# A change to a kernel

A Trainium2 kernel in raw Bass. Each change is traced through the code before it is run; then its result is given, and at the end why.

## The inputs

From the reference program:

~~~python
D_MODEL = 1024
BATCH = 1
SEQ = 512
DEPTH = 2
N_MIXERS = 2
N_A_LAYERS = (DEPTH + N_MIXERS - 1) // N_MIXERS
N_B_LAYERS = DEPTH // N_MIXERS
D_FF = 4 * D_MODEL
RMS_EPS = 1e-6
ROPE_THETA = 10000.0
N_MOD = 6
D_RNN = 1280
LRU_BLOCKS = 5
LRU_BLOCK = D_RNN // LRU_BLOCKS
CONV_WIDTH = 4
LRU_C = 8.0
N_HEADS = 16
HEAD_DIM = D_MODEL // N_HEADS
KV_DIM = HEAD_DIM
IDX_HEADS = 8
IDX_DIM = 64
TOPK_MAX = 256
Q_BLOCK = 128
B_WIDTHS = (N_HEADS * HEAD_DIM, KV_DIM, KV_DIM, IDX_HEADS * IDX_DIM, IDX_DIM, IDX_HEADS)
B_IN = sum(B_WIDTHS)
B_SPLITS = tuple(int(v) for v in np.cumsum(B_WIDTHS)[:-1])
GRID_W = 64
CTX_LEN = 256
NORM_EPS = 1e-6
GDN_HEADS = 8
GDN_DK = 64
GDN_DV = 64
GDN_CONV = 5
GDN_CHUNK = 64
GDN_QK_W = GDN_HEADS * GDN_DK
GDN_V_W = GDN_HEADS * GDN_DV
MLA_HEADS = 8
MLA_NOPE = 64
MLA_ROPE = 32
MLA_V = 64
MLA_Q_LORA = 256
MLA_KV_LORA = 128
NA_HEADS = 8
NA_DIM = 64
NA_WIN_H = 8
NA_WIN_W = 16
NA_W = NA_HEADS * NA_DIM
GQA_HEADS = 8
GQA_KV_HEADS = 2
def setup_inputs(seed=0):
    out = dict(first_inputs(seed))
    for name, value in second_inputs(seed + 1).items():
        if name != "x":
            out[name + "_2"] = value
    return out
def setup_inputs(seed=0):
    import zlib
    import numpy as np
    out = dict(_drawn_inputs(seed))
    spreads = {}
    factors = {'norm_mix_g': 3.137,
     'norm_ffn_g': 3.414,
     'a_conv_b': 3.861,
     'a_gate_r_b': 8.0,
     'a_gate_i_b': 8.0,
     'b_q_norm_g': 8.0,
     'b_k_norm_g': 8.0,
     'b_mod_2': 6.067,
     'g_pre_mix_2': 5.113,
     'g_post_mix_2': 7.026,
     'g_pre_ffn_2': 4.87,
     'g_post_ffn_2': 21.812,
     'gdn_a_log_2': 3.469,
     'gdn_out_norm_2': 8.0,
     'mla_q_norm_2': 8.0,
     'mla_w_q_up_2': 3.057,
     'mla_kv_norm_2': 8.0,
     'na_rpb_2': 64.0,
     'gqa_q_norm_2': 21.572,
     'gqa_k_norm_2': 8.0}
    for name, (base, spread) in spreads.items():
        noise = np.random.default_rng([zlib.crc32(name.encode()), seed]).standard_normal(out[name].shape)
        drawn = base * np.exp(spread * noise) if base else spread * noise
        out[name] = jnp.asarray(drawn.astype(out[name].dtype))
    for name, factor in factors.items():
        out[name] = (out[name] * factor).astype(out[name].dtype)
    return out
~~~

## The kernel

This version passes the check below. Parts that the changes do not touch are left out, as marked.

~~~python
from contextlib import ExitStack
import numpy as np
import concourse.bass as bass
from concourse import mybir
F32 = mybir.dt.float32
F32R = mybir.dt.float32r
ALU = mybir.AluOpType
ACT = mybir.ActivationFunctionType
AXX = mybir.AxisListType.X
S, C, ST = 512, 256, 768
NEG = -1.0e30
GONE = -3.0e38
PANEL = 32
# ... lines 14 to 20 stand in the diff
    def stat(name, nmt, nkt, mt0=0):
        for m in range(mt0, mt0 + nmt):
# ... lines 23 to 89 left out
def constants():
# ... lines 91 to 106 left out
    lv = []
# ... lines 108 to 114 left out
    col = p % 64
# ... lines 116 to 119 left out
    def axial(rot_dim):
        n = rot_dim // 4
        inv = (np.float32(10000.0) ** (-np.arange(n, dtype=np.float32) / np.float32(n))).astype(np.float32)
        row, cl = (t // 64).astype(np.float32), (t % 64).astype(np.float32)
# ... lines 124 to 140 left out
    def up(self, *events):
        self.n += self.step
        for ev in events:
            self.when[ev] = self.n
        return self.sem, self.step
    def now(self):
        return self.sem, self.n
# ... lines 148 to 153 left out
    def at(self, *event):
        for s in self.all:
            if event in s.when:
                return s.sem, s.when[event]
        assert Stage.counting, (self.name, event)
        return self.pe.sem, 0
# ... lines 160 to 164 left out
        self.load = e.dma_start
    def wait_ge(self, sem, value):
        if value > self.had.get(id(sem), 0):
            self.e.wait_ge(sem, value)
            self.had[id(sem)] = value
# ... lines 170 to 172 left out
        self.mm, self.tr = e.matmul, e.transpose
# ... lines 174 to 180 left out
        self.tt, self.ts, self.cp, self.memset = e.tensor_tensor, e.tensor_scalar, e.tensor_copy, e.memset
# ... lines 182 to 192 left out
def col(x, w=128):
    return slice(x * w, (x + 1) * w)
def par(y):
    return slice(64 * y, 64 * y + 64)
def h3(a):
    return a.rearrange("p (h d) -> p h d", d=64)
def g3(a):
    return a.rearrange("p (h d) -> p h d", d=128)
def two(a, y):
    return a.rearrange("p (x two c) -> p x two c", two=2, c=64)[:, :, y, :]
def bc(a, n):
    return a.unsqueeze(2).broadcast_to([128, a.shape[1], n])
# ... lines 205 to 240 left out
        self.where = {t: i for i, t in enumerate(self.plan) if t is not None}
# ... lines 242 to 257 left out
    def __init__(self, st, jobs, alloc_tiles, d_ada, sems, early=()):
        self.st, self.jobs, self.d_ada, self.sems, self.early = st, jobs, d_ada, sems, early
        self.slots = alloc_tiles(2, 2048)
        self.products = alloc_tiles(1, 1024)[0] if any(len(j[1]) > 1 for j in jobs) else None
# ... lines 262 to 299 left out
def program(nc, d_w, d_ada, d_const, d_rope, d_par, d_cond, d_rpb, d_x, d_ctx, d_out):
    with ExitStack() as es:
        with nc.sbuf_tensor("SB", [128, SBW], F32) as SB:
# ... lines 303 to 307 left out
        def alloc(n):
            a = SB[:, pos[0]:pos[0] + n]
            pos[0] += n
            assert pos[0] <= SBW, pos[0]
            return a
# ... lines 313 to 323 left out
        XREG = SB[:, x0:x0 + 8 * ST]
        spill = nc.dram_tensor("spill", [128, 8 * ST], F32, kind="Internal").ap()
        w0 = pos[0]
        wslot = tiles(NSLOT, PANEL * 128)
# ... lines 328 to 363 left out
        W = Weights(wslot, [sem(f"panel_landed{i}") for i in range(NSLOT)])
# ... lines 365 to 369 left out
        def rounded_tiles(name, n, w, at=None):
# ... lines 371 to 379 left out
        def stage(name, at=arena0):
# ... lines 381 to 392 left out
        GLP = SB[:, kept + 480:kept + 528]
# ... lines 394 to 400 left out
        def modulation(st, jobs, early=()):
# ... lines 402 to 408 left out
        def panels(e, name, k, m, ahead=NSLOT):
            p = W.where[name, k, m] // PANEL
            while W.fetched < min(p + ahead, W.npanel):
                q = W.fetched
                W.fetched += 1
                if q >= NSLOT:
                    for st in stages:
                        for s in (st.pe, st.pool):
                            if ("panel", q - NSLOT) in s.when:
                                e.wait_ge(s.sem, s.when["panel", q - NSLOT])
                e.load(wslot[q % NSLOT], d_w[q, :, :]).then_inc(W.sems[q % NSLOT], 16)
        def linear(e, st, g0, ring, name, mts, nkt, xs, chunks, ready, m=128, each=None, free=0):
# ... lines 421 to 495 left out
        def linear3(e, st, g0, ring, sp, name, mts, ks, xs, chunks, ready, each=None, free=0):
# ... lines 497 to 565 left out
        def inv_rms(e, A, r, lo, n, waits, key, count=1024.0):
# ... lines 567 to 802 left out
        def add_square(v, D, st, acc, t, mt, lo=0, n=S):
# ... lines 804 to 988 left out
        class Attention:
# ... lines 990 to 1008 left out
            def scores(self, s, nk):
                at = self.score_at[s % len(self.score_at)]
                return PSB[:, at:at + nk]
# ... lines 1012 to 1155 left out
            def bank(self, i, c):
                u = self.uses.index((i, c))
                before = self.uses[u - len(self.hbanks)] if u >= len(self.hbanks) else None
                return self.hbanks[u % len(self.hbanks)], before
# ... lines 1160 to 1231 left out
        def squares_act(e, A, st, mt, x, acc, SQ, lo=0, n=S):
# ... lines 1233 to 1573 left out
        def even(m):
# ... lines 1575 to 1688 left out
            def dve(v):
# ... lines 1690 to 1732 left out
                v.cp(GLP[0:64, :], gl2[0:64, :, 0]).then_inc(*D.up())
                v.cp(GLP[64:128, :], gl2[64:128, :, 1]).then_inc(*D.up())
# ... lines 1735 to 1741 left out
        def mla(QKV, GT, MIXb, RAW, AB, mark, spill_landed):
# ... lines 1743 to 1747 left out
            T, rq, rk = tiles(3, S), alloc(ST), alloc(ST)
            QK = [[(XREG[:, a:a + ST], XREG[:, a + ST:a + 2 * ST]) for a in (4 * ST * y, 4 * ST * y + 2 * ST)]
                  for y in range(2)]
            RT = tiles(2, S)
            att = Attention(st, 4, 6,
                            lambda h, b, l, n: [(QK[(h // 2) % 2][h % 2][0][0:96, col(b)],
                                                 QK[(h // 2) % 2][h % 2][1][0:96, (0 if b < 4 else S) + l:(0 if b < 4 else S) + l + n])],
                            lambda h, b, j: VT[(0 if b < 4 else 4) + j][:, h * 64:h * 64 + 64],
                            lambda b: ST if b < 4 else C, lambda h, b: None,
# ... lines 1757 to 1768 stand in the diff
                for c in range(2):
                    if u + c >= 2:
                        e.wait_ge(*st.at("tbank", u + c - 2))
                for k in range(2):
                    t, landed = W.tile("qup", k, h)
                    e.wait_ge(*landed)
                    for c, (lo, n) in enumerate(BOTH):
                        done = [("transposed", u + c)] if k else []
                        e.mm(tb[(u + c) % 2][0:96, 0:n], t[:, 0:96], QD[k][:, lo:lo + n], k == 0, k == 1).then_inc(
                            *P.up(*done, *(W.done("qup", k, h) if c else [])))
                u += 2
                t, landed = W.tile("kvk", 0, h)
                e.wait_ge(*landed)
                for c, (lo, n) in enumerate(BOTH):
                    e.wait_ge(*st.at("tbank", u + c - 2))
                    e.mm(tb[(u + c) % 2][0:64, 0:n], t[:, 0:64], KVD[:, lo:lo + n]).then_inc(
                        *P.up(("transposed", u + c), *(W.done("kvk", 0, h) if c else [])))
# ... lines 1786 to 1790 left out
            def project_act(e, h, u):
                qh, kh = QK[h // 2 % 2][h % 2]
                for dst, rows, key in ((qh, 96, "q"), (kh, 64, "k")):
                    for c, (lo, n) in enumerate(BOTH):
                        e.wait_ge(*st.at("transposed", u))
                        if h >= 4 and key == "q" and c == 0:
                            e.wait_ge(*st.at("score", 12 * (h // 2 - 1) - 1))
# ... lines 1798 to 1886 left out
            def pool(e):
# ... lines 1888 to 1897 left out
                for y in range(2):
                    for hh in range(2):
                        e.cp(QK[y][hh][1][64:96, :], KPE[64:96, :]).then_inc(*G.up(("k_pe", 2 * y + hh)))
# ... lines 1901 to 1919 left out
        def gdn(QKV, qkv0, GT, Ob, at):
# ... lines 1921 to 1923 left out
            O = [Ob[:, b * 512:(b + 1) * 512] for b in range(6)]
            KB, KB1, DECAY = alloc(512), alloc(512), tiles(2, 1024)
            SS = tiles(2, 512)
            VB, KD, U, TQ = (tiles(2, 512) for _ in range(4))
            AT = tiles(2, 1024)
            Yd = tiles(2, 1024)
# ... lines 1930 to 1940 stand in the diff
            decay_in, beta_in, blocks_out, blocks_in, inverse_out, inverse_in = (
                [sem(f"{x}{d}") for d in range(2)] for x in
                ("decay_in", "beta_in", "blocks_out", "blocks_in", "inverse_out", "inverse_in"))
            hg = small(1)
            tok = (4, 5, 0, 1, 2, 3), (5, 4, 3, 2, 1, 0)
            uses = {(0, "kk", 0): 1, (0, "kk", 1): 3}
            def use(*key):
                uses[key] = len(uses) + 2
            def use_front(n, *keys):
# ... lines 1950 to 1983 stand in the diff
            def free(e, *key):
                before = order.get(uses[key] - 8)
                if before:
                    e.wait_ge(*st.at("read", *before))
            def chunk(n):
                s, d = divmod(n, 2)
                c = tok[d][s]
                return d, c, col(c), c * 16 + d * 8
            def chunk_of(tile_, c):
# ... lines 1993 to 2020 stand in the diff
                for y in range(2):
                    e.load(kb(n)[par(y), :], gate_rows[1, u, y * 512:(y + 1) * 512].partition_broadcast(64)).then_inc(beta_in[d], 16)
            def blocks_sp(e, n):
# ... lines 2024 to 2030 stand in the diff
                e.load(BLK[d], blocks[d].rearrange("m b r c -> (m b) (r c)")).then_inc(blocks_in[d], 16)
            def inverse_sp(e, n):
                d = n % 2
                e.wait_ge(*st.at("inverse", n))
                e.load(inverses[d].rearrange("m b r c -> (m b) (r c)"), INV[d]).then_inc(inverse_out[d], 16)
                e.wait_ge(inverse_out[d], 16 * (n // 2 + 1))
                e.wait_ge(*st.at("cleared", n))
                for b in range(8):
                    e.load(g3(DTd[d])[col(b, 16), :, col(b, 16)], inverses[d, :, b].rearrange("m r c -> r m c")).then_inc(inverse_in[d], 16)
            def kk_pe(e, n):
                d, c, cl, j0 = chunk(n)
                for y in range(2):
                    free(e, n, "kk", y)
                e.wait_ge(*st.at("key_beta", n))
                for x in range(4):
                    for y in range(2):
                        e.mm(bank(n, "kk", y)[:, col(x)], KT[x][par(y), cl], kb(n)[par(y), col(x)]).then_inc(*P.up(("kk", n, y)))
            def front_pe(e, i):
                if i == 48:
                    for y in range(2):
                        e.wait_ge(*mst.at("score_read", 42 + y))
                    kk_pe(e, 0)
            def pe(e):
                e.wait_ge(later_landed, 16)
                def kk(n):
                    if n < 12:
                        kk_pe(e, n)
                def kq(n):
                    if n < 12:
                        d, c, cl, j0 = chunk(n)
                        for y in range(2):
                            free(e, n, "kq", y)
                        for x in range(4):
                            for y in range(2):
                                e.mm(bank(n, "kq", y)[:, col(x)], KT[x][par(y), cl], QT[x][par(y), cl]).then_inc(*P.up(("kq", n, y)))
                def tokens(n, i):
                    if n < 12:
                        d, c, cl, j0 = chunk(n)
                        free(e, n, "tok", i)
                        for f in range(4):
                            e.tr(bank(n, "tok", i)[:, col(f)], (KT, VT_)[i][f][:, cl], ident).then_inc(*P.up(("tok_T", n, i)))
                def past(n, i):
                    if 2 <= n < 12:
                        d, c, cl, j0 = chunk(n)
                        e.wait_ge(*st.at("state", n - 2))
                        free(e, n, "vq", i)
                        for x in range(4):
                            e.mm(bank(n, "vq", i)[:, col(x)], (KT, QT)[i][x][:, cl], SS[d][:, col(x)]).then_inc(*P.up(("vq", n, i)))
                def out(b):
                    free(e, "out", b)
                    e.wait_ge(*st.at("o_normed", b))
# ... lines 2082 to 2091 stand in the diff
                    if n == 11:
                        out(5)
                    e.wait_ge(inverse_in[d], 128 * (n // 2 + 1))
                    for y in range(2):
# ... lines 2096 to 2101 stand in the diff
                            e.mm(bank(*key)[:, 0:128], ident, ident)
# ... lines 2103 to 2119 stand in the diff
                                e.wait_ge(*st.at("dt", n, y, lv - 1))
                        for h in range(8):
                            for y in range(2):
                                e.mm(bank(n, "d", y, lv)[par(y), col(h, 64)], g3(DTd[d])[par(y), h, par(y)], g3(Yd[d])[par(y), h, par(y)]).then_inc(
                                    *P.up(("dy", n, y, lv)))
                    def turned(lv):
                        for y in range(2):
                            free(e, n, "t", y, lv)
                            e.wait_ge(*st.at("d", n, 1, lv))
                            for x in range(4):
                                e.tr(bank(n, "t", y, lv)[:, col(x)], DM[g0 + y][:, col(x)], ident).then_inc(*P.up(("dt_T", n, y, lv)))
# ... lines 2131 to 2150 stand in the diff
                        e.wait_ge(*st.at("y", n, y, 6))
                        e.wait_ge(*st.at("dt", n, y, 5))
# ... lines 2153 to 2180 stand in the diff
                e.wait_ge(*st.at("decay_arg", n))
                for x in range(4):
                    j = j0 + 2 * x + y
                    t = dec(n)[:, col(4 * y + x)]
                    e.act(t, t, ACT.Exp, bias=NG[:, j:j + 1]).then_inc(*A.up(("decay", n, y)))
# ... lines 2186 to 2188 left out
            def act(e):
                def decay(n):
                    if n < 12:
# ... lines 2192 to 2198 stand in the diff
                    e.act(squares[b], O[b], ACT.Square).then_inc(*A.up(("o_square", b)))
                def inv_rms_of(b, rr):
                    e.wait_ge(*st.at("o_square_sum", b))
                    e.act(rr, rr, ACT.Ln, scale=1.0 / 64, bias=K["eps"]).then_inc(*A.up())
# ... lines 2203 to 2210 stand in the diff
                    for y in range(2):
                        e.wait_ge(*st.at("dt_T", n, y, 3))
                        e.act(DM[g0 + y], bank(n, "t", y, 3), ACT.Copy).then_inc(*A.up(("d", n, y, 3), ("read", n, "t", y, 3)))
                    r, q = par(1 - d), par(d)
                    for lv in (4, 5):
                        if lv == 5:
                            for y in range(2):
                                e.wait_ge(*st.at("md", n, y, 6))
                                e.act(g3(Y[g0 + y])[r, :, q], h3(bank(n, "y", y, 6)[r, 0:256]), ACT.Copy).then_inc(*A.up(("y", n, y, 6), ("read", n, "y", y, 6)))
                        for y in range(2):
# ... lines 2221 to 2227 stand in the diff
                            square(3)
                    e.wait_ge(*st.at("u_sum", n))
                    if n >= 2:
                        e.wait_ge(*st.at("o_sum", n - 2))
                    e.act(U[d], bank(n, "u"), ACT.Copy).then_inc(*A.up(("u", n), ("read", n, "u")))
                    if n == 10:
                        e.tables(LOG_EXP)
                        inv_rms_of(4, rms[:, 0:32])
                    if n == 11:
                        inv_rms_of(3, rms[:, 32:40])
                square(0)
                inv_rms_of(0, rms[:, 40:48])
            def decay_arg_dve(v, n):
                d, c, cl, j0 = chunk(n)
                v.wait_ge(decay_in[d], 16 * (n // 2 + 1))
                v.tt(g3(dec(n)), g3(dec(n)), K[("negF", "negB")[d]].unsqueeze(1).broadcast_to([128, 8, 128]), ALU.add).then_inc(
                    *D.up(("decay_arg", n)))
                v.wait_ge(beta_in[d], 32 * (n // 2 + 1))
                v.tt(g3(kb(n)), g3(kb(n)), chunk_of(4, c), ALU.mult).then_inc(*D.up(("key_beta", n)))
            def products_dve(v, n, y):
# ... lines 2248 to 2256 stand in the diff
                    decay_arg_dve(v, (i - 40) // 2)
                elif i == 50:
                    products_dve(v, 0, 0)
                    products_dve(v, 0, 1)
            def dve(v):
                v.wait_ge(later_landed, 16)
                def decay_arg(n):
                    if n < 12:
                        decay_arg_dve(v, n)
                def products(n, y):
                    if n < 12:
                        products_dve(v, n, y)
                def past(n):
                    if 2 <= n < 12:
                        d, c, cl, j0 = chunk(n)
                        v.wait_ge(*st.at("vq", n, 0))
                        v.wait_ge(*st.at("o_sum", n - 2))
                        v.tt(h3(U[d]), h3(bank(n, "vq", 0)), bc(BE[:, j0:j0 + 8], 64), ALU.mult).then_inc(*D.up(("past", n), ("read", n, "vq", 0)))
                def carried(n):
                    if 2 <= n < 12:
                        d, c, cl, j0 = chunk(n)
                        v.wait_ge(*st.at("vq", n, 1))
                        v.wait_ge(*st.at("o_added", n - 2))
                        v.tt(h3(TQ[d]), h3(bank(n, "vq", 1)), bc(EG[:, j0:j0 + 8], 64), ALU.mult).then_inc(
                            *D.up(("carried", n), ("read", n, "vq", 1)))
                def scores(n, y):
                    if n < 12:
                        d = n % 2
                        v.wait_ge(*st.at("kq", n, y))
                        if n >= 2:
                            v.wait_ge(*st.at("o_sum", n - 2))
                        av = AT[d].rearrange("p (x two c) -> p x two c", two=2, c=128)[:, :, y, :]
                        v.tt(av, g3(bank(n, "kq", y)), g3(dec(n)[:, y * 512:(y + 1) * 512]), ALU.mult).then_inc(
                            *D.up(("at", n, y), ("read", n, "kq", y)))
                def keys(n):
                    if n < 12:
                        d, c, cl, j0 = chunk(n)
                        v.wait_ge(*st.at("tok_T", n, 0))
                        if n >= 2:
                            v.wait_ge(*st.at("s_sum", n - 2))
                        v.tt(h3(KD[d]), h3(bank(n, "tok", 0)), bc(FT[:, j0:j0 + 8], 64), ALU.mult).then_inc(*D.up(("kd", n), ("read", n, "tok", 0)))
                def values(n):
                    if n < 12:
                        d, c, cl, j0 = chunk(n)
                        v.wait_ge(*st.at("tok_T", n, 1))
                        if n >= 2:
                            v.wait_ge(*st.at("u_sum", n - 2))
                        v.tt(h3(VB[d]), h3(bank(n, "tok", 1)), bc(B[:, j0:j0 + 8], 64), ALU.mult).then_inc(
                            *D.up(("vb", n), ("read", n, "tok", 1), *([("rest", n)] if n < 2 else [])))
                place = {5: 0, 2: 1, 1: 2, 4: 3, 3: 4, 0: 5}
                def sums(b):
                    v.wait_ge(*st.at("o_square", b))
                    at = 8 * place[b]
                    v.red(rms[:, at:at + 8], h3(squares[b]), AXX, ALU.add).then_inc(*D.up(("o_square_sum", b)))
                def normed(b):
                    v.wait_ge(*st.at("o_rms", b if b in (3, 0) else 4))
                    at = 8 * place[b]
                    v.tt(h3(O[b]), h3(O[b]), bc(rms[:, at:at + 8], 64), ALU.mult).then_inc(*D.up(("o_normed", b)))
                def gated(b):
                    v.wait_ge(*st.at("o_T", b))
                    for f in range(4):
                        v.stt(QKV[f][:, col(b)], bank("out", b)[:, col(f)], hg, GT[f][:, col(b)], ALU.mult, ALU.mult).then_inc(
                            *D.up(("read", "out", b)))
                after(v, st)
# ... lines 2321 to 2334 stand in the diff
                        for y in range(2):
                            v.wait_ge(*st.at("md", n, y, lv))
                            if n >= 2 or lv > 4:
                                v.wait_ge(*(st.at("dy", n, y, lv - 1) if lv > 4 else st.at("dy", n - 2, y, 6)))
# ... lines 2339 to 2346 stand in the diff
                            v.tt(t, t, h3(bank(n, "d", y, lv)[par(y), :]), ALU.subtract).then_inc(*D.up(("d", n, y, lv), ("read", n, "d", y, lv)))
                        if lv == 4:
                            past(n + 1)
                        if n == 11 and lv == 4:
                            normed(2)
# ... lines 2352 to 2359 stand in the diff
                        v.wait_ge(*st.at("dt", n, y, 5))
                        v.tt(t_, t_, h3(bank(n, "d", y, 6)[q, 0:256]), ALU.subtract).then_inc(*D.up(("dt", n, y, 6), ("read", n, "d", y, 6)))
                    if n == 10:
                        sums(5), sums(2), sums(1), sums(4)
                    if n == 11:
                        normed(1)
# ... lines 2366 to 2404 stand in the diff
                    e.memset(INV[d], 0.0).then_inc(*G.up())
                    e.wait_ge(*G.now())
                    e.memset(INV[d][:, 0:256:17], 1.0).then_inc(*G.up())
                    e.wait_ge(blocks_in[d], 16 * (n // 2 + 1))
                    for k in range(15, 0, -1) if d == 0 else range(15):
# ... lines 2410 to 2413 left out
                        e.tt(t, a3[:, r, k:k + 1].broadcast_to(shape), x3[:, k:k + 1, c].broadcast_to(shape), ALU.mult).then_inc(*G.up())
                        e.wait_ge(*G.now())
                        e.tt(x3[:, r, c], x3[:, r, c], t, ALU.subtract).then_inc(*G.up(("inverse", n)))
# ... lines 2417 to 2422 stand in the diff
                def inverse(n):
                    if n < 12:
                        inverse_pool(e, n)
# ... lines 2426 to 2443 stand in the diff
            P, A, D, G = st.all
            MIX = [QKV[f] for f in range(4)] + [MIXb[:, (4 + f) * ST:(5 + f) * ST] for f in range(4)]
            Y = tiles(8, ST)
            acc, SQ = alloc(ST), tiles(2, S)
            ring = (0, 1, 2, 3, 4, 5)
            post = Post(st, 0, m, "gqm", 2, Y, acc, SQ, True, True, "ffn2_0")
            def sp(e):
                panels(e, "e_out", 0, 0)
                after(e, st)
                e.load(XREG, spill).then_inc(spill_landed, 16)
                for mt in range(8):
                    panels(e, "e_out", 7, mt)
            def pe(e):
                after(e, st)
                linear(e, st, 0, ring, "e_out", range(8), 8, MIX, BOTH, lambda k, lo: [])
# ... lines 2459 to 2853 left out
        W.fetched = 0
        for st in stages:
# ... lines 2856 to 2878 left out
    up, kv = a["mla_w_q_up_2"][0], a["mla_w_kv_up_2"][0].reshape(128, 8, 128)
# ... lines 2880 to 2935 left out
        for col in range(64):
# ... lines 2937 to 2960 left out
~~~

## The check

Each version is built for the chip and then run in the instruction-level simulator with its race detector on. The run must end, and the outputs must be finite and agree with the reference within bounds. A version can fail by a data race, a semaphore race, a deadlock, NaN or inf, wrong values, a read of memory that it has not written, or a refusal by the build. The simulator fills memory that was never written with NaN and refuses most reads of bytes that still belong to an earlier tile.

## Change 1, to the kernel above

~~~diff
--- before.py
+++ after.py
@@ -14,7 +14,9 @@
 NSLOT = 2
 SBW = 53000
 GROUP = 8
-BUSY = {("y", 4): 4, ("d", 4): 2, ("y", 5): 2, ("d", 5): 4, ("y", 6): 5, ("u", 6): 1}
+BUSY = {("y", 4): lambda n: 0 if 1 <= n < 10 else 4, ("d", 4): lambda n: 1 if 1 <= n < 11 else 5,
+        ("y", 5): lambda n: 2 if n < 11 else 5, ("d", 5): lambda n: 0 if n < 11 else 4,
+        ("y", 6): lambda n: 1 if 1 <= n < 11 else 5, ("u", 6): lambda n: 1}
 FF2 = ((0, 4), (4, 8), (8, 12), (12, 16), (16, 19), (19, 22))
 def weight_plan():
     plan = []
@@ -1757,12 +1759,15 @@
                             lambda p: OUT[p], lambda h: [st.at("q", h, 1), st.at("k", h, 1), st.at("q_turned", h), st.at("k_pe", 3)],
                             u0=10)
             tb = att.tbanks
+            def first_out(tile_):
+                return min(NSLOT, W.where["e_out", 0, 0] // PANEL + 1 - W.where[tile_] // PANEL)
             def sp(e):
                 after(e, st)
                 panels(e, "kvv", 0, 0)
                 for h in range(8):
-                    panels(e, "qup", 1, h)
-                    panels(e, "kvk", 0, h)
+                    panels(e, "qup", 1, h, first_out(("qup", 1, h)))
+                    panels(e, "kvk", 0, h, first_out(("kvk", 0, h)))
+                panels(e, "e_out", 0, 0, 1)
                 gdn_front["sp"](e)
             def project_pe(e, h, u):
                 qh, kh = QK[h // 2 % 2][h % 2]
@@ -1930,11 +1935,17 @@
             Y = [Yd[d][:, y * 512:(y + 1) * 512] for d in range(2) for y in range(2)]
             BLK, INV = ([RX[par(d), i * 256:(i + 1) * 256] for d in range(2)] for i in range(2))
             OUTER = [RX[par(d), 512:576] for d in range(2)]
-            MTd, DMd, DTd = ([XREG[:, i * 2048 + d * 1024:i * 2048 + (d + 1) * 1024] for d in range(2)] for i in range(3))
-            DM, DT, MT = ([a[d][:, y * 512:(y + 1) * 512] for d in range(2) for y in range(2)] for a in (DMd, DTd, MTd))
-            dec = lambda n: DECAY[n % 2]
+            late = W.where["e_out", 0, 0] // PANEL
+            spare = wslot[(late + 1) % NSLOT]
+            MTn, DMd, DTd = ([XREG[:, i * 2048 + d * 1024:i * 2048 + (d + 1) * 1024] for d in range(2)] for i in range(3))
+            MTn = [spare[:, 0:1024]] + MTn
+            DECAY = [spare[:, 1024:2048]] + DECAY
+            DM, DT = ([a[d][:, y * 512:(y + 1) * 512] for d in range(2) for y in range(2)] for a in (DMd, DTd))
+            mt_of = lambda n: MTn[n % 3]
+            dec = lambda n: DECAY[n % 3]
             kb = lambda n: (KB, KB1)[n % 2]
             mst = stages[stages.index(st) - 1]
+            rms_at = alloc(48)
             assert pos[0] <= kept
             blocks = nc.dram_tensor("diagonal_blocks", [2, 8, 8, 16, 16], F32, kind="Internal").ap()
             inverses = nc.dram_tensor("inverse_blocks", [2, 8, 8, 16, 16], F32, kind="Internal").ap()
@@ -1950,34 +1961,44 @@
                 if n < 12:
                     for key in keys:
                         use(n, *key)
+            use_front(1, ("kk", 0), ("kk", 1))
             use_front(0, ("kq", 0), ("kq", 1), ("tok", 0), ("tok", 1))
-            use_front(1, ("kk", 0), ("kk", 1), ("kq", 0), ("kq", 1), ("tok", 0), ("tok", 1))
+            use_front(2, ("kk", 0), ("kk", 1))
             for n in range(12):
                 if n == 11:
                     use("out", 5)
                 use(n, "t", 0, 3), use(n, "t", 1, 3)
-                for kind, lv in (("y", 4), ("d", 4), ("y", 5), ("t", 4), ("d", 5), ("y", 6)):
-                    use(n, kind, 0, lv), use(n, kind, 1, lv)
-                    if 1 <= n < 11 and kind in "yd" and lv == 4:
-                        use(n + 1, "vq", "yd".index(kind))
-                    if n == 11 and (kind, lv) == ("t", 4):
-                        use("out", 4)
-                use_front(n + 2, ("kk", 0), ("kk", 1))
+                if 1 <= n < 10:
+                    use(n - 1, "s"), use(n - 1, "o")
+                use(n, "y", 0, 4), use(n, "y", 1, 4)
+                if 1 <= n < 11:
+                    use(n + 1, "vq", 0)
+                use(n, "d", 0, 4), use(n, "d", 1, 4)
+                use_front(n + 1, ("tok", 0), ("tok", 1))
+                use(n, "y", 0, 5), use(n, "y", 1, 5)
+                use(n, "t", 0, 4), use(n, "t", 1, 4)
+                if n == 11:
+                    use("out", 4)
+                use_front(n + 1, ("kq", 0), ("kq", 1))
+                use(n, "d", 0, 5), use(n, "d", 1, 5)
+                if 1 <= n < 11:
+                    use(n + 1, "vq", 1)
+                use(n, "y", 0, 6), use(n, "y", 1, 6)
+                use_front(n + 3, ("kk", 0), ("kk", 1))
                 use(n, "t", 0, 5), use(n, "t", 1, 5)
                 use(n, "d", 0, 6), use(n, "d", 1, 6)
                 use(n, "u")
-                use_front(n + 2, ("kq", 0), ("kq", 1), ("tok", 0))
-                if n < 10:
+                if n == 9:
                     use(n, "s")
                 if n == 11:
                     use("out", 2), use("out", 1)
-                use(n, "o")
-                use_front(n + 2, ("tok", 1))
+                if n >= 9:
+                    use(n, "o")
             use("out", 3), use("out", 0)
             complete = {5: 2, 4: 3, 2: 8, 1: 9, 3: 10, 0: 11}
-            SQ = [DECAY[i][:, j * 512:(j + 1) * 512] for i in range(2) for j in range(2)]
+            SQ = [dec(10)[:, 0:512], dec(10)[:, 512:1024], KB, KB1]
             squares = {5: SQ[0], 4: SQ[1], 2: SQ[2], 1: SQ[3], 3: SQ[0], 0: SQ[1]}
-            rms = KB[:, 0:48]
+            rms = rms_at
             order = {u: key for key, u in uses.items()}
             def bank(*key):
                 return banks[uses[key] % 8]
@@ -1993,28 +2014,35 @@
                 first = qkv0 + tile_ * ST
                 return SB[:, first:first + 4 * ST].rearrange("p (x t) -> p x t", t=ST)[:, :, col(c)]
             def front_sp(e):
-                panels(e, "e_out", 0, 0)
                 e.wait_ge(rows_out, 32)
                 e.wait_ge(*mst.at("q_turn", 7))
+                e.wait_ge(*mst.at("panel", late - 1))
                 gates_in(e, 0)
-                e.wait_ge(*mst.at("score", 35))
                 gates_in(e, 1)
+                gates_in(e, 2)
                 blocks_sp(e, 0)
                 inverse_sp(e, 0)
             def sp(e):
                 after(e, st)
-                for n in range(12):
-                    if n < 10:
-                        gates_in(e, n + 2)
-                    if n < 11:
-                        blocks_sp(e, n + 1)
-                        inverse_sp(e, n + 1)
+                blocks_sp(e, 1)
+                gates_in(e, 3)
+                inverse_sp(e, 1)
+                blocks_sp(e, 2)
+                for n in range(10):
+                    if n < 8:
+                        gates_in(e, n + 4)
+                    if n < 9:
+                        blocks_sp(e, n + 3)
+                    inverse_sp(e, n + 2)
+                e.wait_ge(*st.at("md", 9, 1, 6))
+                e.wait_ge(*st.at("at", 9, 1))
+                panels(e, "e_out", 0, 0)
             def gates_in(e, n):
                 d, c, cl, j0 = chunk(n)
                 u = 2 * c + d
-                if n >= 2:
-                    e.wait_ge(*st.at("at", n - 2, 1))
-                    e.wait_ge(*st.at("mt", n - 2, 1))
+                if n >= 3:
+                    e.wait_ge(*st.at("at", n - 3, 1))
+                    e.wait_ge(*st.at("mt", n - 3, 1))
                 e.load(dec(n), gate_rows[0, u].partition_broadcast(128)).then_inc(decay_in[d], 16)
                 if n >= 2:
                     e.wait_ge(*st.at("kk", n - 2, 1))
@@ -2024,7 +2052,7 @@
                 d = n % 2
                 e.wait_ge(*st.at("mt", n, 1))
                 for b in range(8):
-                    e.load(blocks[d, :, b].rearrange("m r c -> r m c"), g3(MTd[d])[col(b, 16), :, col(b, 16)]).then_inc(blocks_out[d], 16)
+                    e.load(blocks[d, :, b].rearrange("m r c -> r m c"), g3(mt_of(n))[col(b, 16), :, col(b, 16)]).then_inc(blocks_out[d], 16)
                 e.wait_ge(blocks_out[d], 128 * (n // 2 + 1))
                 if n >= 2:
                     e.wait_ge(*st.at("inverse", n - 2))
@@ -2082,10 +2110,24 @@
                     for f in range(4):
                         e.tr(bank("out", b)[:, col(f)], O[b][:, col(f)], ident).then_inc(*P.up(("o_T", b)))
                 after(e, st)
-                for n in range(2):
-                    if n:
-                        kk(n)
-                    kq(n), tokens(n, 0), tokens(n, 1)
+                def out_of(n):
+                    d = n % 2
+                    free(e, n, "o")
+                    e.wait_ge(*st.at("u", n))
+                    e.wait_ge(*st.at("at", n, 0))
+                    e.wait_ge(*st.at("at", n, 1))
+                    for h in range(8):
+                        e.mm(bank(n, "o")[:, col(h, 64)], AT[d][:, col(h)], U[d][:, col(h, 64)]).then_inc(*P.up(("o_sum", n)))
+                def state(n):
+                    d = n % 2
+                    free(e, n, "s")
+                    e.wait_ge(*st.at("u", n))
+                    e.wait_ge(*st.at("kd", n))
+                    for h in range(8):
+                        e.mm(bank(n, "s")[par(h % 2), col(h // 2, 64)], KD[d][:, col(h, 64)], U[d][:, col(h, 64)]).then_inc(*P.up(("s_sum", n)))
+                kk(1)
+                kq(0), tokens(0, 0), tokens(0, 1)
+                kk(2)
                 for n in range(12):
                     d, c, cl, j0 = chunk(n)
                     g0 = 2 * d
@@ -2096,6 +2138,9 @@
                         free(e, n, "t", y, 3)
                         for x in range(4):
                             e.tr(bank(n, "t", y, 3)[:, col(x)], DT[g0 + y][:, col(x)], ident).then_inc(*P.up(("dt_T", n, y, 3)))
+                    if 1 <= n < 10:
+                        state(n - 1)
+                        out_of(n - 1)
                     r, q = par(1 - d), par(d)
                     def busy(count, *key):
                         for _ in range(count):
@@ -2103,17 +2148,17 @@
                     def doubled(lv):
                         for y in range(2):
                             free(e, n, "y", y, lv)
-                        busy(BUSY["y", lv], n, "y", 0, lv)
+                        busy(BUSY["y", lv](n), n, "y", 0, lv)
                         for y in range(2):
                             e.wait_ge(*st.at("d", n, y, lv - 1))
                         for h in range(8):
                             for y in range(2):
-                                e.mm(bank(n, "y", y, lv)[par(y), col(h, 64)], g3(MTd[d])[par(y), h, par(y)], g3(DMd[d])[par(y), h, par(y)]).then_inc(
+                                e.mm(bank(n, "y", y, lv)[par(y), col(h, 64)], g3(mt_of(n))[par(y), h, par(y)], g3(DMd[d])[par(y), h, par(y)]).then_inc(
                                     *P.up(("md", n, y, lv)))
                     def corrected(lv):
                         for y in range(2):
                             free(e, n, "d", y, lv)
-                        busy(BUSY["d", lv], n, "d", 0, lv)
+                        busy(BUSY["d", lv](n), n, "d", 0, lv)
                         for y in range(2):
                             e.wait_ge(*st.at("y", n, y, lv))
                             if lv > 4:
@@ -2131,20 +2176,22 @@
                     doubled(4)
                     past(n + 1, 0)
                     corrected(4)
-                    past(n + 1, 1)
+                    tokens(n + 1, 0), tokens(n + 1, 1)
                     doubled(5)
                     turned(4)
                     if n == 11:
                         out(4)
+                    kq(n + 1)
                     corrected(5)
+                    past(n + 1, 1)
                     for y in range(2):
                         free(e, n, "y", y, 6)
-                    busy(BUSY["y", 6], n, "y", 0, 6)
+                    busy(BUSY["y", 6](n), n, "y", 0, 6)
                     e.wait_ge(*st.at("d", n, 1, 5))
                     for y in range(2):
                         for x in range(4):
-                            e.mm(bank(n, "y", y, 6)[r, col(x, 64)], g3(MT[g0 + y])[q, x, r], g3(DM[g0 + y])[q, x, q]).then_inc(*P.up(("md", n, y, 6)))
-                    kk(n + 2)
+                            e.mm(bank(n, "y", y, 6)[r, col(x, 64)], g3(mt_of(n))[q, 4 * y + x, r], g3(DM[g0 + y])[q, x, q]).then_inc(*P.up(("md", n, y, 6)))
+                    kk(n + 3)
                     turned(5)
                     for y in range(2):
                         free(e, n, "d", y, 6)
@@ -2153,28 +2200,18 @@
                         for x in range(4):
                             e.mm(bank(n, "d", y, 6)[q, col(x, 64)], g3(Y[g0 + y])[r, x, q], g3(DT[g0 + y])[r, x, r]).then_inc(*P.up(("dy", n, y, 6)))
                     free(e, n, "u")
-                    busy(BUSY["u", 6], n, "u")
+                    busy(BUSY["u", 6](n), n, "u")
                     e.wait_ge(*st.at("rest", n))
                     for y in range(2):
                         e.wait_ge(*st.at("dt", n, y, 6))
                     for h in range(8):
                         e.mm(bank(n, "u")[:, col(h, 64)], DT[g0 + h % 2][:, col(h // 2)], VB[d][:, col(h, 64)]).then_inc(*P.up(("u_sum", n)))
-                    kq(n + 2)
-                    tokens(n + 2, 0)
+                    if n == 9:
+                        state(n)
                     if n == 11:
                         out(2), out(1)
-                    e.wait_ge(*st.at("u", n))
-                    if n < 10:
-                        free(e, n, "s")
-                        e.wait_ge(*st.at("kd", n))
-                        for h in range(8):
-                            e.mm(bank(n, "s")[par(h % 2), col(h // 2, 64)], KD[d][:, col(h, 64)], U[d][:, col(h, 64)]).then_inc(*P.up(("s_sum", n)))
-                    free(e, n, "o")
-                    e.wait_ge(*st.at("at", n, 0))
-                    e.wait_ge(*st.at("at", n, 1))
-                    for h in range(8):
-                        e.mm(bank(n, "o")[:, col(h, 64)], AT[d][:, col(h)], U[d][:, col(h, 64)]).then_inc(*P.up(("o_sum", n)))
-                    tokens(n + 2, 1)
+                    if n >= 9:
+                        out_of(n)
                 out(3), out(0)
             def decay_act(e, n, y):
                 d, c, cl, j0 = chunk(n)
@@ -2192,7 +2229,7 @@
                         for y in range(2):
                             decay_act(e, n, y)
                 def square(b):
-                    for w in (st.at("o_added", complete[b]), st.at("kq", 11, 1), st.at("at", 11, 1), st.at("mt", 11, 1)):
+                    for w in (st.at("o_added", complete[b]), st.at("at", 10, 1), st.at("mt", 11, 1)):
                         e.wait_ge(*w)
                     if b in (3, 0):
                         e.wait_ge(*st.at("o_square_sum", 5 if b else 4))
@@ -2203,8 +2240,7 @@
                     e.wait_ge(*A.now())
                     e.act(rr, rr, ACT.Exp, scale=-0.5).then_inc(*A.up(("o_rms", b)))
                 after(e, st)
-                for w in (st.at("at", 1, 1), st.at("mt", 1, 1)):
-                    e.wait_ge(*w)
+                decay(2)
                 for n in range(12):
                     d, c, cl, j0 = chunk(n)
                     g0 = 2 * d
@@ -2221,7 +2257,7 @@
                             e.wait_ge(*st.at("dt_T", n, y, lv))
                             e.act(DT[g0 + y], bank(n, "t", y, lv), ACT.Copy).then_inc(*A.up(("dt", n, y, lv), ("read", n, "t", y, lv)))
                         if lv == 4:
-                            decay(n + 2)
+                            decay(n + 3)
                         if lv == 4 and n == 10:
                             square(5), square(4), square(2), square(1)
                         if lv == 5 and n == 11:
@@ -2248,9 +2284,9 @@
                 d = n % 2
                 v.wait_ge(*st.at("kk", n, y))
                 v.wait_ge(*st.at("decay", n, y))
-                if n >= 2:
-                    v.wait_ge(*st.at("md", n - 2, y, 6))
-                v.tt(MT[2 * d + y], bank(n, "kk", y), dec(n)[:, y * 512:(y + 1) * 512], ALU.mult).then_inc(
+                if n >= 3:
+                    v.wait_ge(*st.at("md", n - 3, y, 6))
+                v.tt(mt_of(n)[:, y * 512:(y + 1) * 512], bank(n, "kk", y), dec(n)[:, y * 512:(y + 1) * 512], ALU.mult).then_inc(
                     *D.up(("mt", n, y), ("read", n, "kk", y)))
             def front_dve(v, i):
                 if i in (40, 42):
@@ -2321,14 +2357,34 @@
                 v.ts(hg, Pm["onorm"], 0.5, None, ALU.mult).then_inc(*D.up())
                 for d in range(2):
                     v.memset(SS[d], 0.0).then_inc(*D.up())
-                for n in range(2):
-                    if n:
-                        products(n, 0), products(n, 1)
-                    scores(n, 0), keys(n), scores(n, 1), values(n)
+                def state(n):
+                    d, c, cl, j0 = chunk(n)
+                    if n >= 2:
+                        v.wait_ge(*st.at("vq", n, 1))
+                        v.tt(g3(SS[d]), g3(SS[d]), bc(GLP[:, j0 // 2:j0 // 2 + 4], 128), ALU.mult).then_inc(*D.up())
+                        v.wait_ge(*D.now())
+                    v.wait_ge(*st.at("s_sum", n))
+                    for y in range(2):
+                        t = g3(SS[d])[par(y), :, par(y)]
+                        v.tt(t, t, h3(bank(n, "s")[par(y), 0:256]), ALU.add).then_inc(*D.up(("state", n), ("read", n, "s")))
+                def out_of(n):
+                    d = n % 2
+                    v.wait_ge(*st.at("o_sum", n))
+                    if n >= 2:
+                        v.wait_ge(*st.at("carried", n))
+                        v.tt(TQ[d], TQ[d], bank(n, "o"), ALU.add).then_inc(*D.up(("o", n), ("read", n, "o")))
+                    else:
+                        v.cp(TQ[d], bank(n, "o")).then_inc(*D.up(("o", n), ("read", n, "o")))
+                products(1, 0), products(1, 1)
+                scores(0, 0), scores(0, 1), keys(0), values(0)
+                decay_arg(2)
+                products(2, 0), products(2, 1)
                 for n in range(12):
                     d, c, cl, j0 = chunk(n)
                     g0 = 2 * d
-                    decay_arg(n + 2)
+                    if 1 <= n < 10:
+                        state(n - 1)
+                    decay_arg(n + 3)
                     if n == 11:
                         gated(5)
                     for lv in (4, 5):
@@ -2339,8 +2395,10 @@
                             v.tt(g3(Yd[d])[par(y), :, par(y)], h3(bank(n, "y", y, lv)[par(y), :]),
                                  K[("lvF", "lvB")[d]][par(y), lv * 128 + 64 * y:lv * 128 + 64 * y + 64].unsqueeze(1).broadcast_to([64, 8, 64]),
                                  ALU.mult).then_inc(*D.up(("y", n, y, lv), ("read", n, "y", y, lv)))
-                        if lv == 5:
-                            carried(n + 1)
+                        if lv == 5 and n < 11:
+                            values(n + 1), keys(n + 1)
+                        if lv == 4 and 1 <= n < 10:
+                            out_of(n - 1)
                         for y in range(2):
                             v.wait_ge(*st.at("dy", n, y, lv))
                             t = g3(DMd[d])[par(y), :, par(y)]
@@ -2352,8 +2410,9 @@
                         if n == 11 and lv == 5:
                             gated(4)
                     r, q = par(1 - d), par(d)
-                    products(n + 2, 0)
-                    products(n + 2, 1)
+                    scores(n + 1, 0), scores(n + 1, 1)
+                    products(n + 3, 0), products(n + 3, 1)
+                    carried(n + 1)
                     for y in range(2):
                         t_ = g3(DT[g0 + y])[q, :, r]
                         v.wait_ge(*st.at("dy", n, y, 6))
@@ -2366,39 +2425,26 @@
                         sums(3)
                         gated(2), gated(1)
                         normed(3)
-                    if n < 10:
-                        if n >= 2:
-                            v.wait_ge(*st.at("vq", n, 1))
-                            v.tt(g3(SS[d]), g3(SS[d]), bc(GLP[:, j0 // 2:j0 // 2 + 4], 128), ALU.mult).then_inc(*D.up())
-                            v.wait_ge(*D.now())
-                        v.wait_ge(*st.at("s_sum", n))
-                        for y in range(2):
-                            t = g3(SS[d])[par(y), :, par(y)]
-                            v.tt(t, t, h3(bank(n, "s")[par(y), 0:256]), ALU.add).then_inc(*D.up(("state", n), ("read", n, "s")))
-                    keys(n + 2)
-                    v.wait_ge(*st.at("o_sum", n))
-                    if n >= 2:
-                        v.wait_ge(*st.at("carried", n))
-                        v.tt(TQ[d], TQ[d], bank(n, "o"), ALU.add).then_inc(*D.up(("o", n), ("read", n, "o")))
-                    else:
-                        v.cp(TQ[d], bank(n, "o")).then_inc(*D.up(("o", n), ("read", n, "o")))
-                    scores(n + 2, 0)
-                    scores(n + 2, 1)
-                    values(n + 2)
+                    if n == 9:
+                        state(n)
+                    if n >= 9:
+                        out_of(n)
                     if n == 10:
                         normed(5), normed(4)
                 gated(3)
                 sums(0), normed(0), gated(0)
-            def inverse_pool(e, n):
+            def cleared_pool(e, n):
                 if n < 12:
-                    d = n % 2
-                    a3, x3 = (t.rearrange("p (r c) -> p r c", c=16) for t in (BLK[d], INV[d]))
                     if n >= 2:
                         e.wait_ge(*st.at("u_sum", n - 2))
                     if n == 0:
                         e.wait_ge(*mst.at("score", 47))
                     e.wait_ge(*G.now())
-                    e.memset(DTd[d], 0.0).then_inc(*G.up(("cleared", n)))
+                    e.memset(DTd[n % 2], 0.0).then_inc(*G.up(("cleared", n)))
+            def inverse_pool(e, n):
+                if n < 12:
+                    d = n % 2
+                    a3, x3 = (t.rearrange("p (r c) -> p r c", c=16) for t in (BLK[d], INV[d]))
                     if n >= 2:
                         e.wait_ge(inverse_out[d], 16 * (n // 2))
                     e.wait_ge(*G.now())
@@ -2417,6 +2463,7 @@
                     e.wait_ge(*G.now())
             def front_pool(e, i):
                 if i == 53:
+                    cleared_pool(e, 0)
                     inverse_pool(e, 0)
             gdn_front.update(sp=front_sp, pe=front_pe, act=front_act, dve=front_dve, pool=front_pool)
             def pool(e):
@@ -2426,18 +2473,28 @@
                 after(e, st)
                 for b in range(6):
                     e.memset(O[b], 0.0).then_inc(*G.up(("o_zero", b)))
+                def added(n):
+                    c = chunk(n)[1]
+                    e.wait_ge(*st.at("o", n))
+                    e.wait_ge(*st.at("o_zero", c))
+                    if n:
+                        e.wait_ge(*st.at("o_added", n - 1))
+                    e.tt(O[c], O[c], TQ[n % 2], ALU.add).then_inc(*G.up(("o_added", n)))
+                cleared_pool(e, 1)
+                inverse(1)
                 for n in range(12):
-                    d, c, cl, j0 = chunk(n)
-                    inverse(n + 1)
+                    d = n % 2
+                    if n:
+                        cleared_pool(e, n + 1)
+                    inverse(n + 2)
+                    if 1 <= n < 10:
+                        added(n - 1)
                     if 1 <= n < 11:
                         e.wait_ge(*st.at("past", n + 1))
                         e.wait_ge(*st.at("vb", n + 1))
                         e.tt(VB[1 - d], VB[1 - d], U[1 - d], ALU.subtract).then_inc(*G.up(("rest", n + 1)))
-                    e.wait_ge(*st.at("o", n))
-                    e.wait_ge(*st.at("o_zero", c))
-                    if n:
-                        e.wait_ge(*st.at("o_added", n - 1))
-                    e.tt(O[c], O[c], TQ[d], ALU.add).then_inc(*G.up(("o_added", n)))
+                    if n >= 9:
+                        added(n)
             return sp, pe, act, dve, pool
         def even_out(m, QKV, MIXb, at, spill_landed):
             st = stage("e_out", at)
~~~

### Trace

1. Hunks in order.
- `BUSY` entries become functions of n that set dummy matmul counts.
- `mla` `sp` limits its prefetch with `first_out` and calls `panels` for `e_out` with an `ahead` of 1.
- `MT` and `DECAY` gain a third buffer each, `spare[:, 0:1024]` and `spare[:, 1024:2048]`, in weight slot `(late + 1) % NSLOT`. `rms_at` is allocated separately.
- The PSUM `use` order is rewritten. `kk` runs three chunks ahead, `kq` and `tok` one.
- `SQ` moves to `dec(10)`, `KB` and `KB1`.
- `front_sp` drops `score 35`, adds `panel late - 1`, and adds `gates_in(e, 2)`.
- `sp` is reordered. The `at` and `mt` waits of `gates_in` go from n - 2 to n - 3. `blocks_sp` reads `mt_of(n)`.
- `pe`, `act`, `dve` and `pool` follow: `state`/`out_of` are delayed by one chunk, and `cleared_pool` is split from `inverse_pool`.

2. Shapes. `wslot` tiles are `PANEL * 128` = 4096 floats, so `spare[:, 0:2048]` fits. `MTn` has 1 + 2 buffers and `DECAY` 1 + 2, matching `n % 3`. `mt_of(n)[q]` through `g3` has eight blocks, and `4 * y + x` covers 0 to 7, the layout that `mt_of(n)[:, y * 512:(y + 1) * 512]` writes. Counts of zero in `BUSY` give an empty loop.

3. Is slot `late + 1` free when gate rows land in it? Panel `late - 1` held that slot. `front_sp` waits `mst.at("panel", late - 1)`, which closes the old readers. `first_out` gives 2 for a tile in panel `late - 1` and 1 for one in panel `late`, so neither call fetches `late + 1`. At the end, `panels(e, "e_out", 0, 0)` refills the slot after `md(9, 1, 6)` and `at(9, 1)`. Chunks 0, 3, 6 and 9 use `spare`, so those are its last users, and chunk 9's block DMA was waited through `blocks_out`.

4. PSUM by hand. The `uses` table starts with 1 and 3, then `kk(1)` 4, 5; `kq(0)` 6, 7; `tok(0)` 8, 9; `kk(2)` 10, 11. Chunk 0: `t3` 12, 13; `y4` 14, 15; `d4` 16, 17; `tok(1)` 18, 19; `y5` 20, 21; `t4` 22, 23; `kq(1)` 24, 25; `d5` 26, 27; `y6` 28, 29; `kk(3)` 30, 31. `d5` needs 18 and 19 read, and the vector queue issues `values(1), keys(1)` before the lv 5 subtraction. `tok(1)` needs 10 and 11 read, and `products(2, ...)` precedes the loop. `t5` at 32, 33 needs `kq(1)` read by `scores(1)`, which comes after the lv loop and waits only on earlier PE work. No cycle appears here.

5. Does the delayed state recurrence lock? In a middle trip n = 5, PE runs `state(4)` and `out_of(4)` after `turned(3)`-type work. DVE starts with `state(4)`; PE `past(6, 0)` then waits `state(4)`. Pool runs `cleared_pool(6)`, `inverse(7)`, `added(4)`. `inverse(7)` needs `blocks_sp(7)`, issued in sp trip 4 after `gates_in(8)`, whose wait `at(5, 1)` comes from DVE trip 4. Progress holds.

6. Last trips. `state(9)` and `out_of(9..11)` run at the end of their own trip, and `out_of(8)` in trip 9. Uses of `s` and `o` agree: 0 to 8 are allotted in trips 1 to 9, `s` 9 at n == 9, `o` at n >= 9. Every chunk is allotted once.

7. `SQ`. `dec(10)` is `DECAY[1]`; chunk 11 uses `DECAY[2]`. `square` waits `at(10, 1)` and `mt(11, 1)`, and the latter implies `kk(10)` and `kk(11)` have finished with `KB` and `KB1`. Removing the wait on `at(11, 1)` does no harm, since `dec(11)` is not overwritten.

8. Semaphores of the gate loads. `decay_in` is still one per parity: `[sem(f"{x}{d}") for d in range(2)]`. The consumer is unchanged: `v.wait_ge(decay_in[d], 16 * (n // 2 + 1))`. The buffers now rotate by three. Question: can the load for n be in flight before the waiter for n - 2 has passed?
- n = 3: the load waits `at(0, 1)`. DVE issues `decay_arg_dve(1)` in the front (i = 42), before `scores(0, 1)`, so the earlier wait has passed.
- n = 4: it waits `at(1, 1)`, made in DVE trip 0 after `decay_arg(2)`, issued before the loop. Ordered.
- n = 5: it waits `at(2, 1)`, made in trip 1, after `decay_arg(3)` at the start of trip 0. Ordered, and later trips repeat this.
- n = 2: `if n >= 3:` is false, so no wait precedes `e.load(dec(n), ...).then_inc(decay_in[d], 16)`. The wait on `kk(0, 1)` comes only after that load, in front of the `kb` loads.

9. Following n = 2. `front_sp` issues `gates_in(e, 0)`: `dec(0)` with `decay_in[0]` + 16. `gates_in(e, 1)` has no waits. `gates_in(e, 2)` then issues `dec(2)` with another + 16 on `decay_in[0]`. Between the two issues stand only three load issues, no wait. The vector queue's `decay_arg_dve(v, 0)` waits `decay_in[0]` >= 16. Both DMAs may be in flight together, so the total of 16 can be made of parts of each. Does queue order help? The Trainium skill's DMA page says completion is not FIFO per issuing engine, and that two in-flight DMAs sharing a semaphore can satisfy the first one's wait before its data has landed. Nothing else holds `dec(2)` back behind that wait: no line of DVE or PE work is waited on between the two loads. Before the change, `gates_in(2)` waited `at(0, 1)` and `mt(0, 1)`, both after the waiter. That order is now gone.

10. The other per-parity semaphores. `beta_in[0]` for n = 2 comes after `kk(0, 1)`, which follows `key_beta(0)`, which follows its own wait. `blocks_out` is waited for by the issuing queue itself. `blocks_sp(2)` waits `inverse(0)` before `blocks_in`, so pool passed its wait. `inverse_in` for n = 2 waits `cleared(2)`, which needs `u_sum(0)`, after PE's wait. These hold.

11. The removed `score 35` wait may have guarded memory that `dec(2)` or `KB1` shares with the attention stage. The arena addresses and the place of panel `late - 1` in PE order are left out, so nothing is concluded.

12. Forecast: the wait for 16 on `decay_in[0]` can be met by increments of either `dec(0)` or `dec(2)`, with no ordering between the second DMA's increment and that wait. This is a structural fault in the front, met before the main loop. The consequent read of `dec(0)` while it is still being loaded is its data side. A semaphore race is expected to be reported first.

Verdict before the run: it fails with a semaphore race (chance of passing: 8 in 100).

### Result

The version failed with a semaphore race.

~~~text
SemaphoreRace: DVE (I-23254) waits for semaphore $151 decay_in0 >= 16, which can be met by SP (I-380) (incremented it to 16) and also by SP (I-386) (incremented it to 32): on hardware the wait may pass after either.
~~~

## Trying a fix

Steps 8, 9 and 12 found this: `decay_in0` is `decay_in[0]`, DVE's wait for 16 is `decay_arg_dve(v, 0)`, and SP's I-380 and I-386 load `dec(0)` and `dec(2)`. The second load must follow that wait; the event `decay_arg` of chunk n - 2 supplies this.

~~~diff
--- before.py
+++ after.py
@@ -2044,4 +2044,6 @@
                     e.wait_ge(*st.at("at", n - 3, 1))
                     e.wait_ge(*st.at("mt", n - 3, 1))
+                if n >= 2:
+                    e.wait_ge(*st.at("decay_arg", n - 2))
                 e.load(dec(n), gate_rows[0, u].partition_broadcast(128)).then_inc(decay_in[d], 16)
                 if n >= 2:
~~~

The increment to 32 now follows `decay_arg(0)`, hence the wait for 16. Later chunks already had that order. No cycle is added: the same call next waits for `kk(0, 1)`, which needs `key_beta(0)`, issued after `decay_arg(0)` on DVE. No space or semaphore is added. The main risk is a fault hidden so far, such as memory that the removed wait on `score 35` guarded, or an error in the new PSUM order. Chance of passing: 77 in 100.

The patched version passed the check.

The run confirms that ordering the `dec(2)` load behind `decay_arg(0)` removes the race, and that no other fault stops the check; the patched version was not run on a chip. It cures the fault. "The second load must follow that wait" was too strict: the second load could also follow the increments which that wait counts, for instance if SP waited for `decay_in[0]` >= 16 before it issued the `dec(2)` load. For n of 3 and more the new wait adds no order. It gives up having the first and third `dec` loads in flight together, which a `decay_in` semaphore per buffer could keep; that was not tried.

## Why change 1 failed

The rule is in the message and in the Trainium skill's DMA page: two in-flight DMAs that share a semaphore can fill a count before the first has landed. Before the change, the waits on `at` and `mt` of n - 2 put the second load behind the first one's consumer. A chip could thus read `dec(0)` partly loaded (not run).

The trace in hindsight. Steps 8 and 9 decided it, by the true cause. Step 9 is false in "Between the two issues stand only three load issues": there are five, two for `kb(0)`, one for `dec(1)` and two for `kb(1)`. Its point, that no wait stands between them, holds. Step 11 rested on left-out lines and concluded nothing. The patched version does not restore the `score 35` wait, so its pass shows no such fault in the simulator for the `KB1` load. Its `dec(2)` load, though, now follows `decay_arg(0)`, which DVE issues at step 40 of its front, so for the earlier `dec(2)` load of the failing version the question stays open. The pass also bears out, for the simulator only, steps 4 and 5 on the absence of a deadlock and step 10 on the other semaphores. No second fault was named apart from the data side of the same one.

To carry over. When a buffer rotation becomes deeper than its set of DMA semaphores, check that each load is still ordered after the consumer's previous wait on the shared semaphore, or after the increments which that wait counts, especially in the first trips, where the reuse guard is skipped.
